# A change to a kernel

A Trainium2 kernel in Tile. Each change is traced through the code before it is run; then its result is given, and at the end why.

## The inputs

From the reference program:

~~~python
D_MODEL = 1024
BATCH = 1
SEQ = 256
DEPTH = 1
HEAD_DIM = 64
N_HEADS_MOBA = 8
N_HEADS_SB = 8
D_MOBA = N_HEADS_MOBA * HEAD_DIM
D_SB = N_HEADS_SB * HEAD_DIM
MOBA_BLOCK = 256
MOBA_TOP_K = 3
Q_CHUNK = 128
ROPE_THETA = 500000.0
ROPE_DIM = HEAD_DIM // 4
D_FF = 2816
FFN_RES = 0.5
EPS = 1e-6
D_IN = 3 * D_MOBA + 3 * D_SB + 2 * D_MODEL
NEG = -1e30
kernel_name = "hybrid_moba_stickbreaking_macaron"
_drawn_inputs = setup_inputs
def setup_inputs(seed: int = 0) -> dict:
    key = jax.random.key(seed)
    ks = jax.random.split(key, 18)
    def w(k, shape, fan_in):
        return jax.random.normal(k, shape, jnp.float32) * fan_in ** -0.5
    def gain(k):
        return 1.0 + 0.05 * jax.random.normal(k, (DEPTH, D_MODEL), jnp.float32)
    return {
        "x": jax.random.normal(ks[0], (BATCH, SEQ, D_MODEL), jnp.float32),
        "positions": jnp.broadcast_to(jnp.arange(SEQ, dtype=jnp.int32), (BATCH, SEQ)),
        "ffn1_norm": gain(ks[1]),
        "ffn1_w_gate": w(ks[2], (DEPTH, D_MODEL, D_FF), D_MODEL),
        "ffn1_w_up": w(ks[3], (DEPTH, D_MODEL, D_FF), D_MODEL),
        "ffn1_w_down": w(ks[4], (DEPTH, D_FF, D_MODEL), D_FF),
        "mix_norm": gain(ks[5]),
        "w_in": w(ks[6], (DEPTH, D_MODEL, D_IN), D_MODEL),
        "b_gate": 0.02 * jax.random.normal(ks[7], (DEPTH, 2 * D_MODEL), jnp.float32),
        "w_branch_moba": w(ks[8], (DEPTH, D_MOBA, D_MODEL), D_MOBA),
        "w_branch_sb": w(ks[9], (DEPTH, D_SB, D_MODEL), D_SB),
        "w_out": w(ks[10], (DEPTH, D_MODEL, D_MODEL), D_MODEL),
        "ffn2_norm": gain(ks[11]),
        "ffn2_w_gate": w(ks[12], (DEPTH, D_MODEL, D_FF), D_MODEL),
        "ffn2_w_up": w(ks[13], (DEPTH, D_MODEL, D_FF), D_MODEL),
        "ffn2_w_down": w(ks[14], (DEPTH, D_FF, D_MODEL), D_FF),
        "final_norm": 1.0 + 0.05 * jax.random.normal(ks[15], (D_MODEL,), jnp.float32),
    }
def setup_inputs(seed=0):
    import zlib
    import numpy as np
    out = dict(_drawn_inputs(seed))
    spreads = {}
    factors = {'b_gate': 8.0, 'ffn2_norm': 3.029}
    for name, (base, spread) in spreads.items():
        noise = np.random.default_rng([zlib.crc32(name.encode()), seed]).standard_normal(out[name].shape)
        drawn = base * np.exp(spread * noise) if base else spread * noise
        out[name] = __import__('jax').numpy.asarray(drawn.astype(out[name].dtype))
    for name, factor in factors.items():
        out[name] = (out[name] * factor).astype(out[name].dtype)
    return out
~~~

## The kernel

This version passes the check below. Parts that the changes do not touch are left out, as marked.

~~~python
from contextlib import ExitStack
import concourse.bass as bass
import concourse.tile as tile
from concourse import mybir
from concourse.masks import make_identity
from concourse._compat import with_exitstack
F32 = mybir.dt.float32
F32R = mybir.dt.float32r
BF16 = mybir.dt.bfloat16
I32 = mybir.dt.int32
AF = mybir.ActivationFunctionType
ALU = mybir.AluOpType
AX = mybir.AxisListType
PSUM = bass.MemoryType.PSUM
P = 128
T = 256
D = 1024
FF = 2816
KD = D // P
FB = FF // 256
KF = FF // P
HD = 64
NH = 8
EPS = 1e-6
NEG = -1e30
CH = 2
N_TILES = 376
SEVENS = (0, 2, 4, 6), (0, 2, 4, 6)
W_IN = FB * KD + 2 * KF + 3 * len(SEVENS[0])
W_BR = W_IN + 10 * KD
W_OUT = W_BR + 16
W_FFN2 = W_OUT + 2 * KD
TAILS = {1: 7, 2: 4}
WB = 10
HALVES = slice(0, 256), slice(256, 512)
D_SUMS = 2
D_POST = 3
D_TURNED = 3
D_MOVE = 2
D_MOVED = 12
D_LANDED = 6
D_PIECE = 2
D_TURN = 10
D_READY = 7
D_NORM = 4
D_SQUARES = 3
D_EIGHT = 6
D_BOTH = 8
D_PAIR = (6, 1)
D_MERGE = 8
D_GIVEN = ((1, 4), (7, 10))
D_RMS0 = 16
D_RMS1 = 4
AHEAD0 = 4
N_WARM = 6
D_LANE = 11
D_APART = 6
D_MOBA = (7, 5, 7)
D_STICK = (7, 6, 6, 6)
AHEAD = 7
AHEAD_DOWN = 9
INV_FREQ = [
    float.fromhex(s)
    for s in (
        "0x1.0p+0", "0x1.8d275ep-3", "0x1.34119p-5", "0x1.ddee9cp-8",
        "0x1.72ba44p-10", "0x1.1f91fp-12", "0x1.be2188p-15", "0x1.5a0f4ep-17",
    )
]
def _inv_two_pi_pieces(n):
    from fractions import Fraction
    rest = 1 / Fraction(
        "6.283185307179586476925286766559005768394338798750211641949889184615632812572417997256"
    )
    out = []
    for _ in range(n):
        e = 0
        while rest * Fraction(2) ** e < 2048:
            e += 1
        piece = Fraction(int(rest * Fraction(2) ** e)) / Fraction(2) ** e
        out.append(float(piece))
        rest -= piece
    return out
TURNS = _inv_two_pi_pieces(5)
TWO_PI = 6.2831850
class Weave:
    def __init__(self):
        self.now = 0
        self.tasks = []
    def add(self, gen, delay=0, long=False):
        self.tasks.append([self.now + delay, gen, long])
    def begin(self, gen):
        self.add(gen, next(gen))
    def _step(self, task):
        try:
            d = next(task[1])
        except StopIteration:
            self.tasks.remove(task)
            return True
        task[0] = self.now + max(d, 1)
        return d > 0
    def tick(self):
        self.now += 1
        for task in sorted(self.tasks, key=lambda task: task[2]):
            if task[0] <= self.now and self._step(task) and task[2]:
                return
    def flush(self, long=False):
        while any(long or not task[2] for task in self.tasks):
            self.now += 1
            for task in list(self.tasks):
                if long or not task[2]:
                    self._step(task)
def _items():
    out, n = [], 0
    def plain(count):
        nonlocal n
        out.extend((n + i, None) for i in range(count))
        n += count
    for f in range(2):
        plain(FB * KD)
        for g in range(KF // 2):
            if g in SEVENS[f]:
                out.extend((n, j) for j in range(7))
                n += 4
            else:
                plain(4)
        if f == 0:
            plain(W_FFN2 - W_IN)
    assert n == N_TILES
    return out
class Weights:
    def __init__(self, nc, pool, early, sums, stream, gain, bufs, ahead):
        self.early, self.sums, self.items = early, sums, _items()
        self.nc, self.pool, self.stream, self.gain = nc, pool, stream, gain
        self.bufs, self.ahead = bufs, ahead
        self.loaded = self.ready = self.freed = self.at = 0
        self.raw, self.parts, self.behind = {}, {}, {}
    def load(self, n, tiles=0):
        n = min(n, N_TILES // CH)
        while self.loaded < n * CH + tiles:
            c, j = divmod(self.loaded, CH)
            if j == 0:
                nm = f"raw{c}"
                self.raw[c] = self.early(nm) if c < 12 else self.pool.tile([P, CH * 512], F32, name=nm, tag="raw", bufs=4)
            step = 1 if c < 3 else CH
            s = slice(j * 512, (j + step) * 512)
            for piece in HALVES if self.loaded == 0 else (s,):
                self.nc.sync.dma_start(self.raw[c][:, piece], self.stream[c, :, piece])
            self.loaded += step
    def tile(self, s):
        return self.raw[s // CH][:, s % CH * 512:s % CH * 512 + 512]
    def seventh(self, s, j):
        if j < 4:
            if j == 0:
                self.made = {}
            a, b, o = ((1, 0, 3), (3, 1, 4), (3, 3, 5), (2, 5, 6))[j]
            self.made[o] = self.sums(f"T{s}_{o}")
            b = self.made[b] if j > 1 else self.tile(s + b)
            self.nc.vector.tensor_sub(self.made[o], self.tile(s + a), b)
        raw = self.made[j] if j > 2 else self.tile(s + (0, 2, 3)[j])
        return raw, {1: s // CH, 3: s // CH + 1}.get(j)
    def split(self):
        i = self.ready
        s, j = self.items[i]
        used = s // CH if s % CH == CH - 1 else None
        if j is None:
            self.load(s // CH + 1)
            raw = self.tile(s)
        else:
            self.load(s // CH + (2 if j else 1))
            raw, used = self.seventh(s, j)
        hi = self.pool.tile([P, 512], F32R, name=f"wh{i}", tag="wh", bufs=self.bufs)
        lo = self.pool.tile([P, 512], F32R, name=f"wl{i}", tag="wl", bufs=self.bufs)
        g = self.gain(i)
        if g is None:
            self.nc.scalar.copy(hi, raw)
            self.nc.vector.tensor_sub(lo, raw, hi.bitcast(F32))
        else:
            for s in HALVES if i == 0 else (slice(0, 512),):
                self.nc.scalar.activation(hi[:, s], raw[:, s], AF.Copy, scale=g)
                self.nc.vector.scalar_tensor_tensor(lo[:, s], raw[:, s], g, hi[:, s].bitcast(F32),
                                                    op0=ALU.mult, op1=ALU.subtract)
        self.parts[i] = hi, lo
        self.ready += 1
        if i in self.behind:
            self.behind.pop(i)()
        if used is not None:
            del self.raw[used]
            self.load(used + 1 + 4)
    def pump(self):
        if self.ready < min(self.freed + self.bufs, self.at + self.ahead, len(self.items)):
            self.split()
    def get(self, i):
        self.at = max(self.at, i)
        while self.ready <= i:
            assert self.ready < self.freed + self.bufs
            self.split()
        return self.parts[i]
    def done(self, i):
        assert i == self.freed
        self.freed += 1
        del self.parts[i]
@with_exitstack
def hybrid_layer_kernel(ctx, tc, x, xt, pos, g_final, bgate, wstream, out):
    nc = tc.nc
    ctx.enter_context(tc.manual_schedule(engines={mybir.EngineType.PE, mybir.EngineType.SP}))
    ordered = ExitStack()
    ordered.enter_context(tc.manual_schedule())
    consts = ctx.enter_context(tc.tile_pool(name="consts", bufs=1))
    wpool = ctx.enter_context(tc.tile_pool(name="wpool", bufs=1))
    work = ctx.enter_context(tc.tile_pool(name="work", bufs=1))
    psum = ctx.enter_context(tc.tile_pool(name="psum", bufs=1, space=PSUM))
    def acc_bank(nm):
        return psum.tile([P, 512], F32, name=nm, tag="acc", bufs=3)
    def y_bank(nm):
        return psum.tile([P, 512], F32, name=nm, tag="y", bufs=1)
    def two_banks(nm):
        return psum.tile([P, 1024], F32, name=nm, tag="pr", bufs=2)
    def big(nm, dt=F32R):
        return work.tile([P, 1024], dt, name=nm, tag="big", bufs=23)
    def wide(nm, w=768):
        return work.tile([P, w], F32, name=nm, tag="f", bufs=4)
    def wide_r(nm):
        return work.tile([P, 768], F32R, name=nm, tag="r", bufs=4)
    def row512(nm):
        return work.tile([P, 512], F32, name=nm, tag="tok", bufs=4)
    h = [consts.tile([P, D], F32, name=f"h{t}") for t in range(2)]
    first = consts.tile([P, 3 * KD + T], F32, name="first")
    gk = first[:, 0:3 * KD]
    posi = consts.tile([P, 2], I32, name="posi")
    def gain(i):
        for n, (lo, hi) in enumerate(((0, FB * KD), (W_IN, W_BR), (W_FFN2, W_FFN2 + FB * KD))):
            if lo <= i < hi:
                k = (i - lo) % KD
                if n == 0 and i < 2 * KD:
                    k = i // 2
                if n == 2 and i - lo < 3 * KD:
                    k = (i - lo) // 12 * 4 + (i - lo) % 4
                return gk[:, n * KD + k:n * KD + k + 1]
        return None
    W = Weights(nc, wpool, lambda nm: big(nm, F32), row512, wstream, gain, WB, AHEAD0)
    xin = [big(f"xin{j}", F32) for j in range(2)]
    def load_x(queue, k0, k1):
        s = slice(k0 % 4 * T, k0 % 4 * T + (k1 - k0) * T)
        queue.dma_start(xin[k0 // 4][:, s], xt[:, 3 * KD + k0 * T:3 * KD + k1 * T])
    nc.scalar.dma_start(first, xt[:, 0:3 * KD + T])
    W.load(0, 1)
    nc.scalar.preload_act_table_set("silu_and_others")
    W.load(1)
    load_x(nc.sync, 1, 2)
    W.load(2)
    load_x(nc.sync, 2, 3)
    W.load(3)
    load_x(nc.sync, 3, 4)
    W.load(4)
    load_x(nc.sync, 4, 6)
    W.load(6)
    load_x(nc.sync, 6, 8)
    nc.sync.dma_start(h[0], x[0:P, :])
    W.load(7)
    nc.sync.dma_start(h[1], x[P:T, :])
    W.load(8)
    nc.sync.dma_start(posi, pos)
    zeros = consts.tile([P, P], BF16, name="zeros")
    nc.vector.memset(zeros, 0.0)
    ident = consts.tile([P, P], F32, name="ident")
    make_identity(nc, ident)
    mask_a = consts.tile([P, 2, 2 * P], F32, name="mask_a")
    nc.gpsimd.memset(mask_a, 0.0)
    mask4 = mask_a.rearrange("p j (i s) -> p (j i) s", i=2)
    nc.gpsimd.affine_select(out=mask4, in_=mask4, compare_op=ALU.is_ge, fill=NEG,
                            base=0, pattern=[[0, 4], [-1, P]], channel_multiplier=1)
    ones_f = wide("ones_f", 256)
    nc.gpsimd.memset(ones_f, -1.0)
    nc.gpsimd.affine_select(out=ones_f[:, 0:P], in_=ones_f[:, 0:P], compare_op=ALU.is_ge, fill=0.0,
                            base=0, pattern=[[-1, P]], channel_multiplier=1)
    sums = consts.tile([P, 2 * P], F32R, name="sums")
    nc.gpsimd.tensor_copy(sums, ones_f)
    tri, ones = sums[:, 0:P], sums[:, P:2 * P]
    warm = y_bank("warm")
    def keep_warm(banks, stop=True):
        for bank in banks:
            nc.tensor.matmul(bank.rearrange("p (a b) -> p a b", b=P), zeros, zeros.unsqueeze(1).to_broadcast([P, 4, P]),
                             start=True, stop=stop)
    weave = Weave()
    marks = {}
    def mm3(o, ah, al, w, first, last):
        wh, wl = w
        nc.tensor.matmul(o, ah, wh, start=first, stop=False)
        nc.tensor.matmul(o, ah, wl, start=False, stop=False)
        nc.tensor.matmul(o, al, wh, start=False, stop=last)
    def unit(o, a, w, first, last):
        mm3(o, a[0], a[1], w, first, last)
        weave.tick()
        W.pump()
    def unit_pair(os, blocks, w, first, last):
        wh, wl = w
        for o, (ah, al) in zip(os, blocks):
            nc.tensor.matmul(o, ah, wh, start=first, stop=False)
            nc.tensor.matmul(o, al, wh, start=False, stop=False)
        for o, (ah, al) in zip(os, blocks):
            nc.tensor.matmul(o, ah, wl, start=False, stop=last)
            weave.tick()
            W.pump()
    def unit_halves(os, blocks, w):
        for n, q in ((0, 0), (1, 0), (0, 1)):
            for s in HALVES:
                for o, a in zip(os, blocks):
                    nc.tensor.matmul(o[:, s], a[n], w[q][:, s], start=False, stop=False)
        for _ in os:
            weave.tick()
            W.pump()
    def split(dst_h, dst_l, src, hi_engine=None, rest=nc.vector):
        (hi_engine or nc.scalar.copy)(dst_h, src)
        rest.tensor_sub(dst_l, src, dst_h.bitcast(F32))
    def square(t, ms, cols):
        junk = work.tile([P, D], BF16, name=f"sq_{ms.name}", tag="junk", bufs=1)
        nc.scalar.activation(junk[:, cols], h[t][:, cols], AF.Square, scale=1.0 / 32.0, accum_out=ms)
    def inv_rms(t, nm, r):
        v = consts.tile([P, 4], F32, name=f"v_{nm}{t}")
        m, half, e = v[:, 0:1], v[:, 1:2], v[:, 2:3]
        square(t, m, slice(0, D))
        yield 2
        nc.vector.tensor_scalar(m, m, EPS, None, op0=ALU.add)
        nc.vector.tensor_scalar(r.bitcast(I32), m.bitcast(I32), -0.5, 1597463007.0, op0=ALU.mult, op1=ALU.add)
        nc.gpsimd.tensor_scalar(half, m, -0.5, None, op0=ALU.mult)
        for _ in range(3):
            newton(nc.gpsimd, r, half, e)
    def newton(g, r, half, e):
        g.tensor_scalar(e, r, r, half, op0=ALU.mult, op1=ALU.mult)
        g.tensor_scalar(r, e, 1.5, r, op0=ALU.add, op1=ALU.mult)
    class Normed:
        def __init__(self, t, nm):
            self.t, self.nm = t, nm
            self.parts = big(f"{nm}h{t}"), big(f"{nm}l{t}")
            self.r = consts.tile([P, 1], F32, name=f"r_{nm}{t}")
            self.there = set()
        def half(self, c, src=None):
            s = slice(c * 512, c * 512 + 512)
            src = h[self.t][:, s] if src is None else src
            tp = two_banks(f"tp_{self.nm}{self.t}{c}")[:, 0:512]
            for k in range(4):
                nc.tensor.transpose(tp[:, k * P:(k + 1) * P], src[:, k * P:(k + 1) * P], ident)
            split(self.parts[0][:, s], self.parts[1][:, s], tp)
            self.there.add(c)
        def moved(self, c):
            s = slice(c * 512, c * 512 + 512)
            q = big(f"{self.nm}q{self.t}{c}", F32)
            nc.vector.transpose(slots(q[:, 0:512], 4), plain(h[self.t][:, s]))
            yield D_SQUARES
            queues = [nc.sync, nc.gpsimd]
            if self.t == 0:
                queues = [nc.gpsimd, nc.sync, nc.gpsimd] if self.nm == "u" else [nc.gpsimd] + queues * 2
            yield from exchange(q[:, 512:1024], q[:, 0:512], 4, queues, 1)
            yield D_EIGHT
            split(plain(self.parts[0][:, s]), plain(self.parts[1][:, s]), slots(q[:, 512:1024], 4))
            self.there.add(c)
        @staticmethod
        def moved_both(c, norms):
            s = slice(c * 512, c * 512 + 512)
            squares, moved = [big(f"{norms[0].nm}{i}{c}", F32) for i in "sm"]
            for t in range(2):
                nc.vector.transpose(slots(squares, 8)[:, t:t + 7:2], plain(h[t][:, s]))
                yield None if t == 0 else D_SQUARES
            yield from exchange(moved, squares, 8, [nc.sync, nc.gpsimd], 1)
            yield D_BOTH
            for t in range(2):
                split(plain(norms[t].parts[0][:, s]), plain(norms[t].parts[1][:, s]), slots(moved, 8)[:, t:t + 7:2])
                norms[t].there.add(c)
                yield 1
        def rms(self):
            weave.begin(inv_rms(self.t, self.nm, self.r))
        def blk(self, k):
            assert k // 4 in self.there
            return [q[:, k * P:(k + 1) * P] for q in self.parts]
    class Given(Normed):
        made = [big(f"x{q}{j}") for j in range(2) for q in "hl"]
        def __init__(self, t):
            self.t, self.nm = t, "x"
            self.r = consts.tile([P, 1], F32, name=f"r_x{t}")
        @classmethod
        def split(cls, k0, k1):
            s = slice(k0 % 4 * T, k0 % 4 * T + (k1 - k0) * T)
            j = k0 // 4
            src = first[:, 3 * KD:] if k0 == 0 else xin[j][:, s]
            split(cls.made[2 * j][:, s], cls.made[2 * j + 1][:, s], src, nc.vector.tensor_copy if k0 == 0 else None)
        def blk(self, k):
            o = k % 4 * T + self.t * P
            return [q[:, o:o + P] for q in self.made[k // 4 * 2:k // 4 * 2 + 2]]
    def later(f, *args):
        f(*args)
        return
        yield
    def lagged(n, lag):
        for k in range(n + lag):
            if k < n:
                yield 0, k
            if k >= lag:
                yield 1, k - lag
    def slots(q, n):
        return q[:, 0:n * P].rearrange("p (g s w) -> p s g w", g=4, s=n)
    def plain(q):
        return q.rearrange("p (s g w) -> p s g w", g=4, w=32)
    def exchange(moved, squares, n, queues, gap):
        w = 32
        for m in range(16):
            i, j = divmod(m, 4)
            queues[m % len(queues)].dma_start(moved[j * w:j * w + w, i * n * w:(i + 1) * n * w],
                                              squares[i * w:i * w + w, j * n * w:(j + 1) * n * w])
            if m % len(queues) == len(queues) - 1:
                yield gap
    def three_blocks(x, base, banks, evac):
        for c in range(2):
            for t, n in lagged(12, 2 if c else KD - 2):
                b, k = divmod(n, 4)
                i = base + c * 12 + n
                unit(banks(t, b), x[t].blk(c * 4 + k), W.get(i), c == 0 and k == 0, c == 1 and k == 3)
                if t == 1:
                    W.done(i)
                if c == 1 and k == 3:
                    evac(b, t, banks(t, b))
    def ffn(base, xn, nm, on_half, lag, last=False):
        hts, crossed = {}, {}
        squares = {}
        sevens = SEVENS[1 if last else 0]
        def hidden(b, t, bank):
            sh = wide(f"sh_{nm}{b}_{t}", 512)
            silu = nc.scalar.activation(sh[:, 0:256], bank[:, 0:256], AF.Silu, scale=xn[t].r)
            prod = nc.vector.scalar_tensor_tensor(sh[:, 256:512], bank[:, 256:512], xn[t].r, sh[:, 0:256],
                                                  op0=ALU.mult, op1=ALU.mult)
            marks["silu"], marks["prod"] = silu.ins, prod.ins
            p = b // 2
            n = min(8, 4 * (FB - 2 * p))
            if p not in squares:
                squares[p] = big(f"hs_{nm}{b}", F32)
            dst = slots(squares[p], n)[:, b % 2 * 4 + t:b % 2 * 4 + t + 3:2]
            nc.vector.transpose(dst, plain(sh[:, 256:512]))
            if t == 1 and (b % 2 or b == FB - 1):
                weave.add(turn_hidden(p, n), D_TURNED)
        def turn_hidden(p, n):
            moved = big(f"hm_{nm}{p}", F32)
            yield from exchange(moved, squares[p], n, [nc.gpsimd if p > 3 else nc.sync], D_MOVE)
            yield D_MOVED
            hts[p] = big(f"hth_{nm}{p}"), big(f"htl_{nm}{p}")
            split(plain(hts[p][0][:, 0:n * P]), plain(hts[p][1][:, 0:n * P]), slots(moved, n))
            for g in range(2 * p, 2 * p + 2):
                if g in sevens:
                    a11, a21, a12, a22 = (slots(moved, n)[:, g % 2 * 4 + s] for s in range(4))
                    yield D_SUMS
                    raw = wide(f"cs_{nm}{g}", 512)
                    s1, s3, s2, s4 = (plain(raw)[:, s] for s in range(4))
                    nc.vector.tensor_add(s1, a21, a22)
                    nc.vector.tensor_sub(s3, a11, a21)
                    nc.vector.tensor_sub(s2, s1, a11)
                    nc.vector.tensor_sub(s4, a12, s2)
                    yield D_SUMS
                    both = big(f"c_{nm}{g}")
                    split(both[:, 0:512], both[:, 512:1024], raw)
                    crossed[g] = [[both[:, q * 512 + m * P:q * 512 + (m + 1) * P] for q in range(2)] for m in range(4)]
        for b in range(FB):
            if b == 1:
                W.ahead = AHEAD
            if b == 3 and last:
                ordered.enter_context(tc.manual_schedule())
            banks = {}
            if b == 0 and lag == 0:
                pairs = [two_banks(f"gu_{nm}{c}") for c in range(2)]
                os = [[pair[:, t * 512:t * 512 + 512] for t in range(2)] for pair in pairs]
                for i in range(2 * KD):
                    k, c = divmod(i, 2)
                    blocks = [xn[t].blk(k) for t in range(2)]
                    if i == 0:
                        keep_warm(os[c], False)
                        unit_halves(os[c], blocks, W.get(base))
                    else:
                        unit_pair(os[c], blocks, W.get(base + i), k == 0, k == KD - 1)
                    W.done(base + i)
                for c in range(2):
                    for t in range(2):
                        weave.add(later(hidden, c, t, os[c][t]), D_GIVEN[c][t])
            if b == 0 and lag:
                gus = {}
                def gu_bank(t, b):
                    if (t, b) not in gus:
                        if b < 2:
                            pair = two_banks(f"gu_{nm}{b}")
                            gus[0, b], gus[1, b] = pair[:, 0:512], pair[:, 512:1024]
                        else:
                            gus[t, b] = acc_bank(f"gu_{nm}{b}_{t}")
                    return gus[t, b]
                three_blocks(xn, base, gu_bank, lambda b, t, ps: weave.add(later(hidden, b, t, ps), D_PAIR[t] if b < 2 else 0))
            for t, k in lagged(KD, 2) if b > (2 if lag else 1) else ():
                if k == 0:
# ... lines 493 to 497 left out
                if k == KD - 1:
                    weave.add(later(hidden, b, t, banks[t]))
        base += FB * KD
        banks = {}
        def out_bank(t, c):
            if (t, c) not in banks:
                if (t, c) != (1, 1):
                    banks[t, c] = acc_bank(f"dn_{nm}{t}{c}")
                else:
                    banks[t, c] = y_bank(f"dn_{nm}{t}{c}")
            return banks[t, c]
        def down(t, c, k, i, piece=None):
            o = k % 4 * 256 + t * P
            ht = [q[:, o:o + P] for q in hts[k // 4]]
            w = W.get(i)
            if piece is not None:
                if k == head:
                    banks[piece] = two_banks(f"dn_{nm}p{piece}")
                cols = slice(piece * 256, piece * 256 + 256)
                mm3(banks[piece][:, 0:256], *ht, [q[:, cols] for q in w], k == head, k == KF - 1)
                weave.tick()
                W.pump()
            else:
                first = (t, c) not in started
                started.add((t, c))
                unit(out_bank(t, c), ht, w, first, k == (behind if last and (t, c) == (1, 1) else KF - 1))
        def residual(t, c, piece=None):
            if piece is None:
                ps, s = banks[t, c][:, 0:512], slice(c * 512, c * 512 + 512)
            else:
                ps = banks[piece][:, 0:256]
                s = slice(c * 512 + piece * 256, c * 512 + piece * 256 + 256)
            nc.vector.scalar_tensor_tensor(h[t][:, s], ps, 0.5, h[t][:, s], op0=ALU.mult, op1=ALU.add)
        common, started = {}, set()
        def seven(g, i):
            def blk(k, t):
                o = k % 4 * 256 + t * P
                return [q[:, o:o + P] for q in hts[k // 4]]
            if not common:
                for pair in ("XY", "ZV"):
                    both = two_banks(f"dn_{nm}{pair}")
                    common.update(zip(pair, (both[:, 0:512], both[:, 512:1024])))
            s1, s3, s2, s4 = crossed[g]
            for o, a in (("X", blk(2 * g, 0)), ((0, 0), blk(2 * g + 1, 0)), ((0, 1), s4),
                         ("V", s1), ("Z", s3), ("Y", s2), ((1, 0), blk(2 * g + 1, 1))):
                shared, first = o in common, o not in started
                started.add(o)
                unit(common[o] if shared else out_bank(*o), a, W.get(i), first, shared and g == sevens[-1])
                W.done(i)
                i += 1
        def post():
            def add(t, c, src):
                s = slice(c * 512, c * 512 + 512)
                nc.vector.scalar_tensor_tensor(h[t][:, s], src, 0.5, h[t][:, s], op0=ALU.mult, op1=ALU.add)
            xs, w, r, wv = (row512(f"{q}_{nm}") for q in ("xs", "xy", "xyz", "xyv"))
            add(0, 0, common["X"])
            nc.scalar.copy(xs, common["X"])
            yield 1
            nc.vector.tensor_add(w, common["Y"], xs)
            yield 1
            nc.vector.tensor_add(r, common["Z"], w)
            yield 1
            add(1, 0, r)
            yield 1
            nc.vector.tensor_add(wv, common["V"], w)
            yield 1
            add(0, 1, wv)
            yield 1
            rv = row512(f"xyzv_{nm}")
            nc.vector.tensor_add(rv, common["V"], r)
            yield 1
            add(1, 1, rv)
        tail = TAILS[2 if last else 1]
        head = KF - tail
        behind = max(k for k in range(head) if k // 2 not in sevens)
        i = base
        W.ahead = AHEAD_DOWN
        for k in range(head):
            if k // 2 in sevens:
                if k % 2:
                    seven(k // 2, i)
                    i += 7
                    if k // 2 == sevens[-1]:
                        weave.add(post(), D_POST)
                continue
            for c in range(2):
# ... lines 584 to 587 left out
        weave.flush()
        if not last:
            ordered.close()
        base = i
        W.ahead = AHEAD
        if last:
            residual(1, 1)
        for t, c in ((0, 0), (0, 1), (1, 0), (1, 1)) if last else ((0, 0), (1, 0), (0, 1), (1, 1)):
            pieces = (0, 1) if last and (t, c) == (1, 1) else (None,)
            for piece in pieces:
                for k in range(head, KF):
                    i = base + c * tail + k - head
                    down(t, c, k, i, piece)
                    if t == 1 and piece in (None, 1):
                        W.done(i)
                residual(t, c, piece)
# ... lines 604 to 607 left out
    for i, k0, k1 in ((1, 1, 2), (3, 2, 3), (5, 3, 4), (7, 4, 6), (11, 6, 8)):
        W.behind[i] = lambda k0=k0, k1=k1: Given.split(k0, k1)
    for _ in range(2):
        W.split()
    def start():
        yield D_RMS0
        xn[0].rms()
        yield D_RMS1
        xn[1].rms()
    weave.add(start(), 1)
    cos = consts.tile([P, 2, 16], F32, name="cos")
    sin = consts.tile([P, 2, 16], F32, name="sin")
    def rope_tables():
        g = nc.vector
        pf = consts.tile([P, 2], F32, name="pf")
        g.tensor_copy(pf, posi)
        ang = consts.tile([P, 8, 2], F32, name="ang")
        for i in range(8):
            g.tensor_scalar(ang[:, i, :], pf, INV_FREQ[i], None, op0=ALU.mult)
        yield 1
        ang2 = ang.rearrange("p i t -> p (i t)")
        ah = consts.tile([P, 16], F32R, name="ah")
        g.tensor_copy(ah, ang2)
        parts = consts.tile([P, 2, 16], F32, name="aparts")
# ... lines 632 to 635 left out
        pr = consts.tile([P, 5, 32], F32, name="pr")
        yield 1
        for i, c in enumerate(TURNS):
            g.tensor_scalar(pr[:, i, :], parts2, c, None, op0=ALU.mult)
        pr2 = pr.rearrange("p a b -> p (a b)")
        rnd = consts.tile([P, 160], F32, name="rnd")
# ... lines 642 to 647 left out
        f = consts.tile([P, 2, 16], F32, name="turns")
# ... lines 649 to 653 left out
        sc = consts.tile([P, 2, 16], F32, name="sc_turns")
# ... lines 655 to 664 left out
        trig = consts.tile([P, 2, 8, 2], F32, name="trig")
# ... lines 666 to 668 left out
        for t in range(2):
            for half in range(2):
                s = slice(half * 8, half * 8 + 8)
                g.tensor_copy(cos[:, t, s], trig[:, 1, :, t])
                g.tensor_scalar(sin[:, t, s], trig[:, 0, :, t], 1.0 if half else -1.0, None, op0=ALU.mult)
    weave.add(rope_tables(), 100)
    un = [None, None]
    def next_norm(dst, nm):
        both = []
        def on_half(t, c, piece=None):
            def go():
                dst[t].half(c)
                dst[t].rms()
                return
                yield
# ... lines 684 to 686 left out
            elif nm == "z":
                weave.add(later(dst[t].rms), D_NORM)
                if t == 0:
                    both.append(Normed.moved_both(c, dst))
                    next(both[0])
                else:
# ... lines 693 to 699 left out
    rq = [consts.tile([P, 1], F32, name=f"rq{t}") for t in range(2)]
    def project(bi, evac):
        banks = {}
        for t, k in lagged(KD, KD if bi == 0 else 2):
            if k == 0:
                banks[t] = acc_bank(f"in{bi}_{t}")
            i = W_IN + bi * KD + k
            unit(banks[t], un[t].blk(k), W.get(i), k == 0, k == KD - 1)
            if t == 1:
                W.done(i)
            if k == KD - 1:
                evac(t, banks[t])
    def rotate(dst, t):
        d3 = dst.rearrange("p (h d) -> p h d", d=HD)
        t1 = work.tile([P, NH, 16], F32, name=f"t1_{dst.name}", tag="rot1", bufs=2)
        t2 = work.tile([P, NH, 16], F32, name=f"t2_{dst.name}", tag="rot2", bufs=2)
        g = nc.gpsimd
        g.tensor_mul(t1, d3[:, :, 0:16], cos[:, t, :].unsqueeze(1).to_broadcast([P, NH, 16]))
        g.tensor_mul(t2[:, :, 0:8], d3[:, :, 8:16], sin[:, t, 0:8].unsqueeze(1).to_broadcast([P, NH, 8]))
        g.tensor_mul(t2[:, :, 8:16], d3[:, :, 0:8], sin[:, t, 8:16].unsqueeze(1).to_broadcast([P, NH, 8]))
        marks["rot"] = g.tensor_add(d3[:, :, 0:16], t1, t2).ins
    def heads(b0, nm, res, rotary, diagonal):
        for j, which in enumerate("qk"):
            src = {}
            squares = None if rotary else big(f"{which}s{nm}", F32)
            def evac(t, ps, j=j, which=which, src=src, squares=squares):
                dst = row512(f"{which}{nm}{t}")
                if j == 0:
                    if nm == "a":
                        nc.gpsimd.tensor_scalar(rq[t], un[t].r, 0.125, None, op0=ALU.mult)
                    nc.scalar.activation(dst, ps, AF.Copy, scale=rq[t])
                else:
# ... lines 732 to 734 left out
                else:
                    nc.vector.transpose(slots(squares, 8)[:, t:t + 7:2], plain(dst))
                src[t] = dst
            def turn(which=which, src=src, squares=squares):
                if rotary:
                    tp = two_banks(f"{which}tp{nm}")
                else:
                    tp = big(f"{which}m{nm}", F32)
                    yield from exchange(tp, squares, 8, [nc.sync, nc.gpsimd], 1)
                    yield D_LANDED
                for pr in range(4 if rotary else 0):
                    for t in range(2):
                        nc.tensor.transpose(tp[:, pr * 256 + t * P:pr * 256 + (t + 1) * P], src[t][:, pr * P:(pr + 1) * P], ident)
                if which != diagonal:
                    parts = big(f"{which}Th{nm}"), big(f"{which}Tl{nm}")
                    for c in range(2):
                        s = slice(c * 512, c * 512 + 512)
                        if rotary:
                            split(parts[0][:, s], parts[1][:, s], tp[:, s])
# ... lines 754 to 757 left out
                else:
                    tp4 = slots(tp, 8).rearrange("p (c t) g w -> p c t g w", t=2)
                    for c in range(2):
                        for j in range(2):
                            rows = slice(j * HD, j * HD + HD)
                            dst = [q[rows].rearrange("p (c j t g w) -> p c j t g w", c=2, j=2, t=2, g=4)[:, :, j] for q in res["bd"][c]]
                            split(dst[0], dst[1], tp4[rows, c * 2:c * 2 + 2])
# ... lines 765 to 768 left out
            if which == diagonal:
                res["bd"] = [(big(f"bdh{nm}{c}"), big(f"bdl{nm}{c}")) for c in range(2)]
                for c in range(2):
                    for q in res["bd"][c]:
                        for half in range(2):
                            q5 = q[half * HD:(half + 1) * HD].rearrange("p (c j t) -> p c j t", c=2, j=2)
                            nc.gpsimd.memset(q5[:, :, 1 - half, :].bitcast(F32), 0.0)
            project(b0 + j, evac)
            weave.add(turn(), D_TURN if rotary else D_TURNED)
        vs = big(f"vh{nm}"), big(f"vl{nm}")
        def evac_v(t, ps):
            s = slice(t * 512, t * 512 + 512)
            nc.scalar.activation(vs[0][:, s], ps, AF.Copy, scale=un[t].r)
            nc.vector.scalar_tensor_tensor(vs[1][:, s], ps, un[t].r, vs[0][:, s].bitcast(F32),
                                           op0=ALU.mult, op1=ALU.subtract)
            if t == 1:
                res["v"] = [[q[:, s * 512:(s + 1) * 512] for q in vs] for s in range(2)]
        project(b0 + 2, evac_v)
    def pass3(o, a, b, first, last):
        for i, (p, q) in enumerate(((0, 0), (0, 1), (1, 0))):
            nc.tensor.matmul(o, a[p], b[q], start=first and i == 0, stop=last and i == 2, skip_group_check=True)
    def two(ap, w):
        return ap.rearrange("p (j w) -> p j w", w=w)
    def values(pr, v, w0, w1, y, nm):
        ps = y_bank(f"y_{nm}{pr}")
        ps2 = two(ps, 256)
        pc = slice(pr * P, pr * P + P)
        outs = ps2, ps2[:, :, 128:256]
        for i, (p, q) in enumerate(((0, 0), (1, 0), (0, 1))):
            for j, (o, w) in enumerate(zip(outs, (w0, w1))):
                nc.tensor.matmul(o, v[j][p][:, pc], w[q], start=(i, j) == (0, 0), stop=i == 2, skip_group_check=True)
        cs = slice(pr * 256, pr * 256 + 256)
        for j in range(2):
            rows = slice(j * HD, j * HD + HD)
            split(y[0][rows, cs], y[1][rows, cs], ps[rows, j * 256:j * 256 + 256])
    def moba_pair(pr, a, y):
        while "q" not in a or "k" not in a:
            yield 0
        q, k = a["q"][pr], a["k"][pr]
        S = two_banks(f"S{pr}")
        S3 = two(S, 512)
        rows = [slice(j * HD, j * HD + HD) for j in range(2)]
        for ts, ks, cols in ((slice(128, 256), slice(0, 256), slice(0, 256)), (slice(0, 128), slice(0, 128), slice(256, 384))):
            for i, (e, f) in enumerate(((0, 0), (0, 1), (1, 0))):
                for j in range(2):
                    nc.tensor.matmul(S3[:, j, cols], q[e][rows[j], ts], k[f][rows[j], ks],
                                     start=i == 0, stop=i == 2, skip_group_check=True)
        nc.vector.tensor_add(S3[:, :, 128:384], S3[:, :, 128:384], mask_a)
        st = consts.tile([P, 12], F32, name=f"st{pr}")
        nc.vector.reduce_max(st[:, 0:2], S3[:, :, 0:256], axis=AX.X, negate=True)
        nc.vector.reduce_max(st[:, 2:4], S3[:, :, 256:384], axis=AX.X, negate=True)
        p = wide(f"p{pr}")
        pieces = [slice(0, 256), slice(384, 640), slice(256, 384), slice(640, 768)]
        for i, s in enumerate(pieces):
            src = S3[:, i % 2, 0:256] if i < 2 else S3[:, i % 2, 256:384]
            nc.scalar.activation(p[:, s], src, AF.Exp, bias=st[:, i:i + 1], accum_out=st[:, 4 + i:5 + i])
        yield D_MOBA[0]
        nc.vector.reciprocal(st[:, 8:12], st[:, 4:8])
        for i, s in enumerate(pieces):
            nc.vector.tensor_scalar(p[:, s], p[:, s], st[:, 8 + i:9 + i], None, op0=ALU.mult)
        yield D_MOBA[1]
        tp = two_banks(f"ptp{pr}")
        for i, o in enumerate((256, 0, 128, 640, 384, 512)):
            nc.tensor.transpose(tp[:, i * P:(i + 1) * P], p[:, o:o + P], ident)
        ph, pl = wide_r(f"ph{pr}"), wide_r(f"pl{pr}")
        split(ph, pl, tp[:, 0:768])
        yield D_MOBA[2]
        while "v" not in a:
            yield 0
        w = [two(e, 384) for e in (ph, pl)]
        values(pr, a["v"], [e[:, :, 0:256] for e in w], [e[:, :, 256:384] for e in w], y, "a")
    def earlier(p):
        for own in (two(p[:, 0:512], 256)[:, :, 0:128], two(p[:, 512:768], 128)):
            nc.gpsimd.affine_select(out=own, in_=own, compare_op=ALU.is_gt, fill=0.0,
                                    base=0, pattern=[[0, 2], [1, P]], channel_multiplier=-1)
    def stick_pair(pr, b, y):
        while "q" not in b or "k" not in b:
            yield 0
        q, k = b["q"][pr], b["k"][pr]
# ... lines 848 to 863 left out
        yield D_STICK[1]
        for i, s in enumerate((sh, sl)):
            s1 = two(s[:, 512:768], 128)
            nc.tensor.matmul(z[:, 0:512], tri, s[:, 0:512], start=False, stop=False, skip_group_check=True)
            nc.tensor.matmul(z1, tri, s1, start=False, stop=i == 1, skip_group_check=True)
            nc.tensor.matmul(z0[:, :, 128:256], ones, s1, start=False, stop=i == 1, skip_group_check=True)
        w = wide(f"w{pr}")
        marks["exp"] = nc.scalar.activation(w, zz, AF.Exp).ins
# ... lines 872 to 900 left out
    weave.add(lane(0), 36, long=True)
    weave.add(lane(1), 42, long=True)
# ... lines 903 to 905 left out
    for gi in range(4):
        bg = work.tile([P, 512], F32, name=f"bg{gi}", tag="bg", bufs=2)
        src = bgate[gi * 512:(gi + 1) * 512]
        with tc.issue_after(marks["rot"]):
            nc.gpsimd.dma_start(bg, bass.AP(tensor=src.tensor, offset=src.offset, ap=[[0, P], [1, 512]]))
        def evac_g(t, ps, gi=gi, bg=bg):
            if gi % 2 == 0:
                gates[gi // 2, t] = big(f"gate{gi}_{t}", F32)
            g = gates[gi // 2, t][:, gi % 2 * 512:gi % 2 * 512 + 512]
            nc.vector.scalar_tensor_tensor(g, ps, un[t].r, bg, op0=ALU.mult, op1=ALU.add)
        project(6 + gi, evac_g)
    merged = {(t, c): row512(f"m{t}{c}") for t in range(2) for c in range(2)}
    def yk(y, k, t):
        return [q[:, k * 256 + t * P:k * 256 + (t + 1) * P] for q in y]
    def gate_half(br, t, c):
        return gates[br, t][:, c * 512:c * 512 + 512]
# ... lines 922 to 939 left out
    def merge(t, c, ps):
        mb = wide(f"mb{t}{c}", 512)
        nc.vector.tensor_mul(mb, ps, gate_half(1, t, c))
        nc.vector.tensor_add(merged[t, c], merged[t, c], mb)
        def go():
            if mn[t] is None:
                mn[t] = Normed(t, "m")
            mn[t].half(c, merged[t, c])
            return
            yield
        weave.add(go(), D_MERGE)
# ... lines 951 to 976 left out
    def finish(t, c, piece):
        if c == 0:
            fin[t] = (consts.tile([P, 8], F32, name=f"fin{t}"), big(f"hg{t}", F32), [])
# ... lines 980 to 1011 left out
def kernel(**inputs):
# ... lines 1013 to 1016 left out
    def tiles(w, c0, c1):
        return [w[k * P:(k + 1) * P, c0:c1] for k in range(w.shape[0] // P)]
# ... lines 1019 to 1041 left out
    stream = np.ascontiguousarray(
        np.stack(st).reshape(N_TILES // CH, CH, P, 512).transpose(0, 2, 1, 3).reshape(N_TILES // CH, P, CH * 512))
# ... lines 1044 to 1055 left out
    aps = {n: nc.dram_tensor(f"in_{n}", v.shape, mybir.dt.from_np(v.dtype), kind="ExternalInput").ap()
           for n, v in arrays.items()}
    out = nc.dram_tensor("out_0", (T, D), F32, kind="ExternalOutput").ap()
# ... lines 1059 to 1063 left out
~~~

## The check

Each version is built for the chip and then run in the instruction-level simulator with its race detector on. The run must end, and the outputs must be finite and agree with the reference within bounds. A version can fail by a data race, a semaphore race, a deadlock, NaN or inf, wrong values, a read of memory that it has not written, or a refusal by the build. The simulator fills memory that was never written with NaN and refuses most reads of bytes that still belong to an earlier tile. Tile gives a tile its slot at its first write; tiles of one tag take their slots in the order in which the code first writes them, while other ready work may be reordered; a deadlock over slots is found when the kernel is built.

## Change 1, to the kernel above

~~~diff
--- before.py
+++ after.py
@@ -25,13 +25,15 @@
 NEG = -1e30
 CH = 2
 N_TILES = 376
-SEVENS = (0, 2, 4, 6), (0, 2, 4, 6)
+SEVENS = (0, 2, 3, 5, 6), (0, 2, 3, 5, 6)
+ADDED = 0, 1
 W_IN = FB * KD + 2 * KF + 3 * len(SEVENS[0])
 W_BR = W_IN + 10 * KD
 W_OUT = W_BR + 16
 W_FFN2 = W_OUT + 2 * KD
 TAILS = {1: 7, 2: 4}
-WB = 10
+WB = 12
+RAW = 6
 HALVES = slice(0, 256), slice(256, 512)
 D_SUMS = 2
 D_POST = 3
@@ -58,7 +60,9 @@
 D_MOBA = (7, 5, 7)
 D_STICK = (7, 6, 6, 6)
 AHEAD = 7
-AHEAD_DOWN = 9
+AHEAD_DOWN = 11
+AHEAD_LOAD = 13
+AHEAD_ADD = 8
 INV_FREQ = [
     float.fromhex(s)
     for s in (
@@ -128,38 +132,54 @@
     assert n == N_TILES
     return out
 class Weights:
-    def __init__(self, nc, pool, early, sums, stream, gain, bufs, ahead):
-        self.early, self.sums, self.items = early, sums, _items()
+    def __init__(self, nc, pool, early, sums, spare, stream, gain, bufs, ahead):
+        self.early, self.sums, self.spare, self.items = early, sums, spare, _items()
         self.nc, self.pool, self.stream, self.gain = nc, pool, stream, gain
         self.bufs, self.ahead = bufs, ahead
         self.loaded = self.ready = self.freed = self.at = 0
         self.raw, self.parts, self.behind = {}, {}, {}
+        self.made, self.ahead_of = {}, {}
+        for i, (s, j) in enumerate(self.items):
+            if j == 0:
+                for step, lead in enumerate((AHEAD_LOAD, AHEAD_ADD)):
+                    self.ahead_of.setdefault(i - lead, []).append((s, step))
     def load(self, n, tiles=0):
         n = min(n, N_TILES // CH)
         while self.loaded < n * CH + tiles:
             c, j = divmod(self.loaded, CH)
             if j == 0:
                 nm = f"raw{c}"
-                self.raw[c] = self.early(nm) if c < 12 else self.pool.tile([P, CH * 512], F32, name=nm, tag="raw", bufs=4)
+                self.raw[c] = self.early(nm) if c < 12 else self.pool.tile([P, CH * 512], F32, name=nm, tag="raw", bufs=RAW)
             step = 1 if c < 3 else CH
             s = slice(j * 512, (j + step) * 512)
+            if {0, 1} <= set(ADDED) and (c * CH, 0) in self.items:
+                s = slice(0, 512)
             for piece in HALVES if self.loaded == 0 else (s,):
                 self.nc.sync.dma_start(self.raw[c][:, piece], self.stream[c, :, piece])
             self.loaded += step
     def tile(self, s):
         return self.raw[s // CH][:, s % CH * 512:s % CH * 512 + 512]
+    def source(self, s):
+        return self.stream[s // CH, :, s % CH * 512:s % CH * 512 + 512]
+    def given(self, s, step):
+        for n in ADDED:
+            if step == 0:
+                self.made[s, 3 + n] = self.spare(f"T{s}_{3 + n}")
+                self.nc.gpsimd.dma_start(self.made[s, 3 + n], self.source(s + 3 * n))
+            else:
+                self.nc.gpsimd.dma_start(self.made[s, 3 + n], self.source(s + 1), accum_op=ALU.add)
     def seventh(self, s, j):
-        if j < 4:
-            if j == 0:
-                self.made = {}
-            a, b, o = ((1, 0, 3), (3, 1, 4), (3, 3, 5), (2, 5, 6))[j]
-            self.made[o] = self.sums(f"T{s}_{o}")
-            b = self.made[b] if j > 1 else self.tile(s + b)
-            self.nc.vector.tensor_sub(self.made[o], self.tile(s + a), b)
-        raw = self.made[j] if j > 2 else self.tile(s + (0, 2, 3)[j])
+        if 0 < j < 4 and not (j == 1 and 1 in ADDED):
+            a, b, o = ((3, 1, 4), (3, 3, 5), (2, 5, 6))[j - 1]
+            self.made[s, o] = self.sums(f"T{s}_{o}")
+            b = self.made[s, b] if j > 1 else self.tile(s + b)
+            self.nc.vector.tensor_add(self.made[s, o], self.tile(s + a), b)
+        raw = self.made.pop((s, j)) if j > 2 else self.tile(s + (0, 2, 3)[j])
         return raw, {1: s // CH, 3: s // CH + 1}.get(j)
     def split(self):
         i = self.ready
+        for args in self.ahead_of.pop(i, ()):
+            self.given(*args)
         s, j = self.items[i]
         used = s // CH if s % CH == CH - 1 else None
         if j is None:
@@ -185,7 +205,7 @@
             self.behind.pop(i)()
         if used is not None:
             del self.raw[used]
-            self.load(used + 1 + 4)
+            self.load(used + 1 + RAW)
     def pump(self):
         if self.ready < min(self.freed + self.bufs, self.at + self.ahead, len(self.items)):
             self.split()
@@ -216,13 +236,15 @@
     def two_banks(nm):
         return psum.tile([P, 1024], F32, name=nm, tag="pr", bufs=2)
     def big(nm, dt=F32R):
-        return work.tile([P, 1024], dt, name=nm, tag="big", bufs=23)
+        return work.tile([P, 1024], dt, name=nm, tag="big", bufs=20)
     def wide(nm, w=768):
         return work.tile([P, w], F32, name=nm, tag="f", bufs=4)
     def wide_r(nm):
         return work.tile([P, 768], F32R, name=nm, tag="r", bufs=4)
     def row512(nm):
         return work.tile([P, 512], F32, name=nm, tag="tok", bufs=4)
+    def spare512(nm):
+        return work.tile([P, 768], F32, name=nm, tag="r", bufs=4)[:, 0:512]
     h = [consts.tile([P, D], F32, name=f"h{t}") for t in range(2)]
     first = consts.tile([P, 3 * KD + T], F32, name="first")
     gk = first[:, 0:3 * KD]
@@ -237,7 +259,7 @@
                     k = (i - lo) // 12 * 4 + (i - lo) % 4
                 return gk[:, n * KD + k:n * KD + k + 1]
         return None
-    W = Weights(nc, wpool, lambda nm: big(nm, F32), row512, wstream, gain, WB, AHEAD0)
+    W = Weights(nc, wpool, lambda nm: big(nm, F32), row512, spare512, wstream, gain, WB, AHEAD0)
     xin = [big(f"xin{j}", F32) for j in range(2)]
     def load_x(queue, k0, k1):
         s = slice(k0 % 4 * T, k0 % 4 * T + (k1 - k0) * T)
@@ -448,9 +470,9 @@
                     yield D_SUMS
                     raw = wide(f"cs_{nm}{g}", 512)
                     s1, s3, s2, s4 = (plain(raw)[:, s] for s in range(4))
-                    nc.vector.tensor_add(s1, a21, a22)
+                    nc.vector.tensor_sub(s1, a22, a21)
                     nc.vector.tensor_sub(s3, a11, a21)
-                    nc.vector.tensor_sub(s2, s1, a11)
+                    nc.vector.tensor_add(s2, s1, a11)
                     nc.vector.tensor_sub(s4, a12, s2)
                     yield D_SUMS
                     both = big(f"c_{nm}{g}")
@@ -459,6 +481,8 @@
         for b in range(FB):
             if b == 1:
                 W.ahead = AHEAD
+            if b == FB - 1:
+                W.ahead = AHEAD_DOWN
             if b == 3 and last:
                 ordered.enter_context(tc.manual_schedule())
             banks = {}
@@ -548,12 +572,12 @@
         def post():
             def add(t, c, src):
                 s = slice(c * 512, c * 512 + 512)
-                nc.vector.scalar_tensor_tensor(h[t][:, s], src, 0.5, h[t][:, s], op0=ALU.mult, op1=ALU.add)
+                nc.vector.scalar_tensor_tensor(h[t][:, s], src, -0.5 if c else 0.5, h[t][:, s], op0=ALU.mult, op1=ALU.add)
             xs, w, r, wv = (row512(f"{q}_{nm}") for q in ("xs", "xy", "xyz", "xyv"))
             add(0, 0, common["X"])
             nc.scalar.copy(xs, common["X"])
             yield 1
-            nc.vector.tensor_add(w, common["Y"], xs)
+            nc.vector.tensor_sub(w, xs, common["Y"])
             yield 1
             nc.vector.tensor_add(r, common["Z"], w)
             yield 1
~~~

### Trace

**Step 1, the hunks in order.**
- Constants: `SEVENS` has five groups per FFN. `ADDED = 0, 1`, `WB` 10→12, `RAW = 6`, `AHEAD_DOWN` 11, leads of 13 and 8 items.
- `Weights`: `made` is keyed by `(s, o)`, and `ahead_of` schedules `given`.
- `load`: `raw` has 6 slots, and the first chunk of a seven-group loads only columns 0:512.
- `given`: two Pool DMAs per sum, the second accumulating.
- `seventh`: sums 5 and 6 on VectorE, now additions. The refill distance becomes `RAW`.
- `big` 23→20. `spare512` uses tag "r".
- `turn_hidden`: signs of s1 and s2. `W.ahead` rises at `b == FB - 1`.
- `post`: signs of `w` and of the c=1 additions.

**Step 2, algebra.** Call the stream tiles b11, b12, b21, b22. Do the new signs give the same product? Put the old scheme on A'' = [a11, -a12; a21, -a22] and B'' = [b11, -b12; -b21, b22].
- T3'' = -(b11+b12) = -new3. T4'' = b22+b12 = new4. T5'' = new5. T6'' = -b21-T5'' = -new6.
- S1'' = a21-a22 = -new s1. s3 is unchanged. S2'' = -new s2. S4'' = -new s4.
- Products: V = s1·T3 and Z are unchanged, Y flips, and `(1,0)` = a22·T6 is unchanged. `(0,1)` = s4·b22 flips, and so does column 1 of the result.

Thus `tensor_sub(w, xs, common["Y"])` and `-0.5 if c else 0.5` fit, while bank `(0,1)` keeps +0.5 and agrees with the plain groups. Signs close. The subtraction has one PSUM input, as VectorE requires.

**Step 3, counts.** Each FFN uses 88+44 = 132 tiles; 2·132+112 = 376 matches the assertion. `W_IN` = 88+44+15 = 147, which is the number of items. Group starts are at tiles 88+4g (and 332+4g), all even, so a group is exactly two chunks.

**Step 4, the unloaded half chunk.** For s=88, chunk 44 gets columns 0:512 only. Does anything read tile 89 from `raw`? j=0 reads tile s. j=1 is excluded by `not (j == 1 and 1 in ADDED)` and reads s+2. j=2 uses `(3, 3, 5)`: tile s+3 plus `made[s,3]`. j=3 uses `(2, 5, 6)`. Tile s+1 is reached only through `source(s + 1)` in DRAM. No NaN arises here.

**Step 5, the accumulating DMAs.** `made[s,3]` = source(s) + source(s+1), and `made[s,4]` = source(s+3) + source(s+1). The Trainium skill's DMA page permits accumulation only on GpSimd's SWDGE, and says an earlier DMA to those bytes must be awaited by its semaphore. Both are on `nc.gpsimd`, fp32 to fp32, into the same tracked tile, so the write-after-write edge gives the wait. Readers at j=2, 3, 4 come after both in the code.

**Step 6, "r" slots.** Starts are items 88, 99, 106, 117, 124. First writes are at splits 75, 86, 93, 104, 111; last reads at 92, 103, 110, 121, 128.
- At 86: two plus two tiles, four slots.
- At 93: group 0 was read out at 91 and 92.
- At 104: group 2 was read out at 103.
- At 111: group 3 was read out at 110.

Each reuse follows its readers in code order, by one item. `ph` and `pl` are F32R 768 wide, the same bytes, and fall between the FFNs.

**Step 7, "tok" and "raw".** A group writes only sums 5 and 6 to "tok"; four slots suffice. In `post`, `rv` is a fifth tile, but `xs` was last read by `w`. For `raw`, releasing chunk u loads through u+6: six live chunks, six slots. `get` asserts `ready < freed + bufs`; ahead 11 is below 12.

**Step 8, "big" at 20 in the start.** 12 early raws, 2 `xin` and 4 `Given.made` make 18. The raws of the first 16 items are gone before `hidden` writes `hs`.

**Step 9, "big" late in gate/up.** Let E be the last tick of b=7. `turn_hidden(3)` starts at E+4, exchanges to E+34, splits at E+48, and writes `c_` for group 6 at E+52. b=10 ends at E+48, and its last matmuls precede that tick. At E+46 `hs` of p=5 is written: 4 normed parts, 6 `hts`, 4 crossed, `hm3`, `hs4`, `hm4`, `hs5` = 17. At E+48 the 4 parts are released and 2 are added. After E+52: 8 `hts` + 5 crossed + `hs4`, `hm4`, `hs5`, `hm5` = 17. The fifth crossed tile fits.

**Step 10, "big" in the attention part.** `un` 4; moba q, k, v 6; its y 2 if made so; stick `bd` 4, other operand 2, v 2; squares and moved tile 2; gates 4. Together that is at least 26 if all overlap, above 20. Whether they overlap depends on `lane` and on how soon the moba pairs end, and those lines are left out. A late slot only delays a write unless its release lies behind something that waits for it, such as a PE or SP instruction in its fixed order or a later first write of the tag; with three `acc` banks that cycle is conceivable but not shown. It stays open as a risk.

**Step 11, space.** In bytes per partition: big 81920, f 12288, r 12288, tok 8192, junk 2048, rot1 and rot2 2048, bg 4096, raw 24576, wh and wl 49152: 196608. Printed constants: h 8192, first 1120, zeros 256, ident 512, mask_a 2048, sums 1024, rope tables about 2180, `v_`, `r_`, `st`, `fin`, `rq` and `posi` about 430: about 15770. The sum is near 212370 against the 208 KiB that the skill's SBUF page calls approximate (about 212,800). It fits by about 450 bytes before padding. The growth is 4096.

**Step 12, group order.** Groups 2 and 3 both come from p=1, crossed long before the down phase. `head` is 15 and 18, and group 6 ends at k=13. 55 units pass before the first FFN's flush. In the second, k=16 comes after 35 units of sevens and 5 plain k pairs, by which time `hts[4]` (ready 32 ticks after gate/up) exists. Its readers find it.

**Step 13, weighing.** No printed line yields a certain fault. The riskiest new access is the accumulate into `made[s, 3 + n]`, closed by the tracked dependency on one tile and by the slot order of step 6. What remains is 20 `big` slots in the attention part, which could lock up, and the narrow space sum. The forecast is a pass, with deadlock as the leading alternative.

Verdict before the run: it passes the check (chance of passing: 66 in 100).

### Result

The version passed the check. It also gave the right result on a Trainium2 chip.

## Why change 1 passed

A near version deadlocked:

~~~text
DeadlockException: Deadlock detected!
Tile raw6_101 (needed by I-102, InstDMACopy from kernel.py::147) is waiting for a slot of tag 'big' of pool 'work' (bufs=8); all of that tag's slots are held by raw0_78, raw1_84, raw2_88, raw3_92, raw4_95, raw5_97, xin0_75, xin1_76.
If the tiles on a line above must be live at the same time, raise bufs= for their tag or give some of them another tag.
  line 1059, in kernel: with tile.TileContext(nc) as tc:
~~~

From that version to this one (the hunks that bear on the fault; 12 others are left out):

~~~diff
--- before.py
+++ after.py
@@ -217,5 +237,5 @@
         return psum.tile([P, 1024], F32, name=nm, tag="pr", bufs=2)
     def big(nm, dt=F32R):
-        return work.tile([P, 1024], dt, name=nm, tag="big", bufs=8)
+        return work.tile([P, 1024], dt, name=nm, tag="big", bufs=20)
     def wide(nm, w=768):
         return work.tile([P, w], F32, name=nm, tag="f", bufs=4)
~~~

The tight resource is tag "big", cut from 23 slots to 20. The opening code writes `raw0` to `raw5` and both `xin` tiles, then asks for `raw6` through `W.load(7)`. In the near version, `bufs=8` was used up by exactly those six raws and two inputs, and the message names them as the holders while `raw6_101` waits.

Tile's rule, given with the check, is that tiles of one tag are first written in code order. `Given.made` is also "big" and is written after `raw6` and `raw7`. Likely an opening `Given.split` stood ahead of the reads that free `raw0`, so both sides waited; that call is in left-out lines, and the message does not name it.

With `bufs=20`, every early tile has its own slot: 12 early raws, 2 `xin` and 4 `made` tiles are 18. Later, at the end of gate/up, the printed tiles reach 18 again by the trace's timing.

The near run tests only the opening. The accumulating DMAs rest on other lines: both `dma_start` calls of `given` are on `nc.gpsimd`, as the Trainium skill's DMA page requires for accumulate. They write one tracked tile, so Tile orders the second after the first. The half-loaded chunk is safe because tile s+1 is read only through `source(s + 1)`.

The trace in hindsight. The forecast was right. Step 8 decided the place where the near version broke: 12 + 2 + 4 = 18 tiles against 20 slots.

Step 9 is false in "`hm3`, `hs4`, `hm4`, `hs5` = 17": 4 + 6 + 4 + 4 is 18, still under 20.

Step 12 is false in "5 plain k pairs": before k=16 the plain k are 2, 3, 8, 9, 14 and 15, six of them.

Step 10 rested on left-out `lane` lines and stayed open; the passing build shows that 20 slots do not deadlock there. The build also settles step 11's narrow space sum.

To carry over. When a change cuts the slots of a shared tag, count the tiles first written before the first release can happen, in code order, and then recount at each later peak.
